# A change to a kernel

A Trainium2 kernel in Tile. Each change is traced through the code before it is run; then its result is given, and at the end why.

## The inputs

From the reference program:

~~~python
D_MODEL = 1024
BATCH = 1
SEQ = 1024
DEPTH = 1
CHUNK = 64
N_META = 16
HEAD_DIM = 64
H_FOX = 8
H_RWKV = 8
W_FOX = H_FOX * HEAD_DIM
W_RWKV = H_RWKV * HEAD_DIM
LORA_W = 64
LORA_A = 64
LORA_G = 128
N_RWKV_IN = 3 * W_RWKV + LORA_W + LORA_A + LORA_G
N_GATES = 2 * D_MODEL
N_IN = 3 * W_FOX + H_FOX + N_RWKV_IN + N_GATES
D_FF = 2816
CONV_W = 3
Q_BLOCK = 128
NORM_EPS = 1e-6
GN_EPS = HEAD_DIM * 1e-5
IN_SPLITS = (W_FOX, 2 * W_FOX, 3 * W_FOX, 3 * W_FOX + H_FOX, 3 * W_FOX + H_FOX + N_RWKV_IN)
RWKV_SPLITS = (W_RWKV, 2 * W_RWKV, 3 * W_RWKV, 3 * W_RWKV + LORA_W, 3 * W_RWKV + LORA_W + LORA_A)
kernel_name = 'hybrid_fox_rwkv7_streaming_block'
_first_inputs = setup_inputs
~~~

The reference program's inputs, by name, type and shape:

~~~text
x: float32 [1, 1024, 1024]
meta_tokens: float32 [16, 1024]
norm_mix: float32 [1, 1024]
norm_ffn: float32 [1, 1024]
w_in: float32 [1, 1024, 5384]
fox_q_norm: float32 [1, 64]
fox_k_norm: float32 [1, 64]
fox_f_bias: float32 [1, 8]
rwkv_shift_mu: float32 [1, 1792]
rwkv_w0: float32 [1, 512]
rwkv_w_up: float32 [1, 64, 512]
rwkv_a0: float32 [1, 512]
rwkv_a_up: float32 [1, 64, 512]
rwkv_g_up: float32 [1, 128, 512]
rwkv_k_k: float32 [1, 512]
rwkv_k_a: float32 [1, 512]
rwkv_r_k: float32 [1, 8, 64]
rwkv_gn_w: float32 [1, 512]
rwkv_gn_b: float32 [1, 512]
w_branch_fox: float32 [1, 512, 1024]
w_branch_rwkv: float32 [1, 512, 1024]
gate_bias: float32 [1, 2048]
w_out: float32 [1, 1024, 1024]
ffn_up: float32 [1, 1024, 5632]
ffn_conv: float32 [1, 3, 5632]
ffn_down: float32 [1, 2816, 1024]
~~~

## The kernel

This version passes the check below. Parts that the changes do not touch are left out, as marked.

~~~python
import math
from contextlib import ExitStack, nullcontext
import concourse.bass as bass
import concourse.tile as tile
from concourse import mybir
# ... lines 6 to 11 stand in the diff
PSUM = bass.MemoryType.PSUM
DRAM = bass.MemoryType.DRAM
P = 128
D = 1024
KD = 8
SEQ = 1024
N_META = 16
L = 1040
NCH = 17
LP = NCH * 64
D_FF = 2816
NORM_EPS = 1e-6
GN_EPS = 64 * 1e-5
KAPPA = math.exp(-0.5)
NP_ = 4
T0 = 14
LT = L - T0
CW = [(14, 356), (356, 698), (698, 1040)]
CF = [(16, 356), (356, 698), (698, 1040)]
GS = [4, 4, 4, 4, 3, 3]
# ... lines 32 to 38 stand in the diff
                  ("k_k", 4), ("k_a", 4), ("r_k", 4), ("gn_w", 4), ("gn_b", 4), ("gate_b", 16),
                  ("conv", 132), ("f_b", 1)):
    _PCOLS[_name] = (_n, _w)
    _n += _w
NPAR = _n
class K:
    pass
def constants(S):
    nc, A, cp = S.nc, S.A, S.cp
    par = cp.tile([P, NPAR], F32, name="par")
    nc.sync.dma_start(out=par[:], in_=A["par"])
    S.par = lambda name, i=0: par[:, _PCOLS[name][0] + i:_PCOLS[name][0] + i + 1]
    S.pr = lambda name: par[:, _PCOLS[name][0]:_PCOLS[name][0] + _PCOLS[name][1]]
    S.ident = cp.tile([P, P], F32, name="ident")
# ... lines 53 to 62 stand in the diff
    def lin(src, n, a, b):
        t = cp.tile([P, n], F32, name="lin_" + src)
        nc.gpsimd.tensor_scalar(out=t[:], in0=S.pr(src), scalar1=a, scalar2=b, op0=ALU.mult, op1=ALU.add)
        return t
# ... lines 67 to 72 stand in the diff
    S.qg8 = lin("qg", 1, 0.125, 0.0)
    S.bo = cp.tile([P, P], F32, name="bo")
    nc.sync.dma_start(out=S.bo[:], in_=A["bo"])
    S.bo64 = cp.tile([P, P], F32, name="bo64")
    nc.gpsimd.tensor_scalar(out=S.bo64[:], in0=S.bo[:], scalar1=1.0 / 64, scalar2=0.0, op0=ALU.mult, op1=ALU.add)
    S.cmask = cp.tile([P, P], F32, name="cmask")
    nc.sync.dma_start(out=S.cmask[:], in_=A["cmask"])
    amf = S.wp.tile([P, P], F32, name="amf", tag="wf", bufs=3)
    nc.sync.dma_start(out=amf[:], in_=A["amask"])
    S.identb = cp.tile([P, P], BF16, name="identb")
    nc.gpsimd.tensor_copy(out=S.identb[:], in_=S.ident[:])
    S.amask = cp.tile([P, P], BF16, name="amaskb")
    nc.gpsimd.tensor_copy(out=S.amask[:], in_=amf[:])
def stage0(S, p0):
    nc, tc = S.nc, S.tc
    S.w0 = []
    S.xhi = {}
    S.xh = [S.xp.tile([P, L + 2], F32R, name="xh", tag="x") for _ in range(KD)]
    S.xl = [S.xp.tile([P, L + 2], F32R, name="xl", tag="x") for _ in range(KD)]
    for k in range(KD):
        nc.gpsimd.memset(S.xh[k][:, 0:2].bitcast(F32), 0.0)
        nc.gpsimd.memset(S.xl[k][:, 0:2].bitcast(F32), 0.0)
    U = lambda name: p0.tile([P, 390], F32, name=name, tag="u", bufs=NU)
    xs = []
    for c, (t0, t1) in enumerate(G):
        n = t1 - t0
        if c == 0:
            tl = [p0.tile([P, 2, 384], F32, name="xt", tag=("ar", "bk")[k % 2], bufs=2) for k in range(4)]
            for k in range(4):
                nc.sync.dma_start(out=tl[k][:, :, :n], in_=S.A["xT"][:, 2 * k:2 * k + 2, t0:t1])
# ... lines 103 to 109 stand in the diff
        S.w0.append(wload(S, S.A["w_rw"][c], KD) if c < 2 else wload(S, S.A["w_rw"][c], KD, S.gp, "g", 1, 2))
    constants2(S)
    def stats(c):
        n = G[c][1] - G[c][0]
        xt = xs[c]
        sq = []
        na = 2
        for k in range(KD):
            with tc.issue_after(S.xhi[k].ins) if c == 1 else nullcontext():
                sq.append(U("sq"))
                nc.scalar.activation(out=sq[k][:, :n], in_=xt[k][:, :n], func=AF.Square)
# ... lines 121 to 137 stand in the diff
        ps = pss[c]
        n = t1 - t0
        xt = xs[c]
        for k in range(KD):
            nc.vector.scalar_tensor_tensor(out=xt[k][:, :n], in0=xt[k][:, :n], scalar=S.par("norm_mix", k),
                                           in1=ps[:, :n], op0=ALU.mult, op1=ALU.mult)
            S.xhi[k] = nc.scalar.copy(out=S.xh[k][:, 2 + t0:2 + t1], in_=xt[k][:, :n])
            nc.gpsimd.tensor_tensor(out=S.xl[k][:, 2 + t0:2 + t1], in0=xt[k][:, :n],
                                    in1=S.xh[k][:, 2 + t0:2 + t1], op=ALU.subtract)
# ... lines 147 to 155 stand in the diff
        wf = pool.tile([P, 4, P], F32, name="wf", tag=tag + "f", bufs=fb)
        nc.sync.dma_start(out=wf[:, :n], in_=src[:, h:h + n])
        wh = pool.tile([P, 4, P], F32R, name="wh", tag=tag + "h", bufs=wb)
        wl = pool.tile([P, 4, P], F32R, name="wl", tag=tag + "l", bufs=wb)
        nc.scalar.copy(out=wh[:, :n], in_=wf[:, :n])
        nc.gpsimd.tensor_tensor(out=wl[:, :n], in0=wf[:, :n], in1=wh[:, :n], op=ALU.subtract)
        for k in range(n):
            res.append((wh[:, k], wl[:, k]))
    return res
def mm3(S, ps, w, x, first=True, last=True, mark=False):
    nc = S.nc
    n = len(w)
    for k in range(n):
        (wh, wl), (xh, xl) = w[k], x[k]
        nc.tensor.matmul(ps, lhsT=wh, rhs=xh, start=first and k == 0, stop=False)
        nc.tensor.matmul(ps, lhsT=wh, rhs=xl, start=False, stop=False)
        ins = nc.tensor.matmul(ps, lhsT=wl, rhs=xh, start=False, stop=last and k == n - 1)
    if mark:
        S.last_pe = ins
# ... lines 175 to 177 left out
    S.psb = {k: v.split() for k, v in use.items()}
    S.psn = {k: 0 for k in use}
    S.half = {}
# ... lines 181 to 183 left out
def psum(S, tag):
    slots = S.psb[tag]
    n = S.psn[tag] % len(slots)
    S.psn[tag] += 1
    t = slots[n]
    if n and slots[n - 1] == t:
        return S.half[tag][:, 512:1024]
    S.half[tag] = slot(S, t, tag)
    return S.half[tag][:, 0:512]
def split(S, pool, src, tag, shape, hi_eng=None, lo_eng=None, bufs=None):
# ... lines 194 to 196 left out
    nc.scalar.copy(out=h[:], in_=src)
    (lo_eng or nc.gpsimd).tensor_tensor(out=l[:], in0=src, in1=h[:], op=ALU.subtract)
    return h, l
def rw_tile(S, pool, mt, z, w, c):
    nc = S.nc
    mu, mu1 = S.par("mu", mt), S.mu1[:, mt:mt + 1]
    t0, t1 = G[c]
# ... lines 204 to 212 stand in the diff
    x = p1.tile([P, 32, 32], F32, name="x", bufs=1)
    nc.gpsimd.memset(x[32:64], 0.0)
    for f in range(2):
        ps = psum(S, "am")
        for t in range(16):
            for k in range(2):
                nc.tensor.matmul(ps[64 * k:64 * k + n, 32 * t:32 * t + 32], lhsT=at[:, :, 32 * k + 16 * f + t],
                                 rhs=S.ident[0:64, 32 * k:32 * k + 32], start=True, stop=True)
        for k in range(2):
            r = slice(64 * k, 64 * k + n)
# ... lines 223 to 225 left out
    tmp = p1.tile([P, 240], F32, name="xm", bufs=1)
    for s in range(1, 31):
        m = 31 - s
        tv = tmp[:nl, :s * m].rearrange("p (i t) -> p i t", i=s)
# ... lines 230 to 232 left out
    for i, (t0, nt) in enumerate(((0, 11), (11, 11), (22, 10))):
        ps = psum(S, "am")
# ... lines 235 to 238 left out
        for k in range(2):
            r = slice(32 * k, 32 * k + 32)
            cp = nc.scalar.copy if (i + k) % 2 else nc.vector.tensor_copy
            cp(out=at[r, :, 32 * k + t0:32 * k + t0 + nt], in_=ps[r, :n * nt].rearrange("p (t c) -> p c t", c=n))
    hs = p1.tile([64, n, 32], F32, name="hs", bufs=1)
    nc.vector.transpose(out=hs[0:32], in_=at[0:32, :, 0:32])
    for f in range(2):
        ps = psum(S, "am")
        pv = ps.rearrange("p (h t) -> p h t", t=32)
        for j in range(16):
            nc.tensor.matmul(pv[32:64, j], lhsT=at[0:32, 16 * f + j, 32:64], rhs=hs[0:32, 16 * f + j], start=True, stop=True,
                             tile_position=(0, 32))
        nc.scalar.copy(out=hs[32:64, 16 * f:16 * f + 16], in_=pv[32:64])
    for f in range(2):
        ps = psum(S, "am")
        pv = ps.rearrange("p (h t) -> p h t", t=32)
        for j in range(16):
            nc.tensor.matmul(pv[0:32, j], lhsT=hs[32:64, 16 * f + j], rhs=at[32:64, 16 * f + j, 32:64], start=True, stop=True,
                             tile_position=(32, 0))
        nc.scalar.copy(out=at[0:32, 16 * f:16 * f + 16, 32:64], in_=pv[0:32])
    nc.sync.dma_start(out=S.t_d[p], in_=at[:])
def stage1(S):
# ... lines 261 to 271 stand in the diff
        def pads(*tiles):
            for t in tiles:
                nc.gpsimd.memset(t[:, 272:320], 0.0)
        for c in stage0(S, p1):
            t0, t1 = G[c]
            rw_tile(S, p1, 0, sg[:, t0:t1], S.w0[0], c)
            nc.scalar.activation(out=sg[:, t0:t1], in_=sg[:, t0:t1], func=AF.Tanh, scale=0.5)
# ... lines 279 to 311 stand in the diff
            nc.scalar.copy(out=g[:, :n], in_=ps[:, :n])
            nc.sync.dma_start(out=S.g_d[p, :, t0:t1], in_=g[:, :n])
            nc.gpsimd.tensor_scalar(out=sw[:, :n], in0=sw[:, :n], scalar1=0.5, scalar2=0.5, op0=ALU.mult, op1=ALU.add)
            if c == 2:
                pads(sw, tha)
            return sw, tha
        def unit(p, c, zk, zr, zv, sw, tha, at):
            pc = slice(p * P, (p + 1) * P)
            t0, t1 = G[c]
            n = t1 - t0
            nch = -(-n // 64)
            N = 64 * nch
            c0 = t0 // 64
            cs = U("cs")
            nc.vector.tensor_tensor_scan(out=cs[:, :N], data0=mask[:, :N], data1=sw[:, :N], initial=0.0, op0=ALU.mult, op1=ALU.add)
            kf = U("kf")
            nc.scalar.activation(out=kf[:, :N], in_=tha[:, :N], func=AF.Identity, scale=S.kah[:, p:p + 1], bias=S.kab[:, p:p + 1])
            nc.vector.tensor_tensor(out=kf[:, :N], in0=kf[:, :N], in1=zk[:, :N], op=ALU.mult)
            kk = U("kk")
            nc.scalar.activation(out=kk[:, :n], in_=zk[:, :n], func=AF.Square, scale=S.par("k_k", p))
            ex3 = U("ex")
# ... lines 333 to 360 stand in the diff
            nc.vector.scalar_tensor_tensor(out=kk[:, :N], in0=tha[:, :N], scalar=1.0, in1=kk[:, :N], op0=ALU.add, op1=ALU.mult)
            nc.vector.scalar_tensor_tensor(out=bk[:, :nch, 0:64], in0=v3(kk, nch), scalar=0.5, in1=v3(ei, nch), op0=ALU.mult, op1=ALU.mult)
            for b0 in range(0, nch, 3):
                nb = min(3, nch - b0)
                am = p1.tile([P, 3, 2, P], F32, name="am", bufs=2)
                for e in range(2):
                    r = slice(64 * e, 64 * e + 64)
                    ps = psum(S, "am")
                    for j in range(nb):
                        nc.tensor.matmul(ps[:, j * P:(j + 1) * P], lhsT=bk[r, b0 + j, :], rhs=ar[r, b0 + j, :], start=True, stop=True)
                    nc.vector.tensor_tensor(out=am[:, :nb, e], in0=ps[:, :nb * P].rearrange("p (c t) -> p c t", t=P),
                                            in1=S.cmask[:].unsqueeze(1).broadcast_to([P, nb, P]), op=ALU.mult)
                cc = c0 + b0
                nc.gpsimd.tensor_copy(out=at[:, 2 * cc:2 * (cc + nb)].rearrange("p (c e) t -> p c e t", e=2), in_=am[0:64, :nb, :, 0:64])
                nc.sync.dma_start(out=S.am_d[cc:cc + nb, :, 2 * p:2 * p + 2, :].rearrange("c s h t -> s c (h t)"),
                                  in_=am[:, :nb].rearrange("p c h t -> p c (h t)"))
            for b0 in range(0, nch, 3):
                ps = psum(S, "tp")
                nb = min(3, nch - b0)
# ... lines 380 to 383 left out
                nc.sync.dma_start(out=S.bkt_d[c0 + b0:c0 + b0 + nb, :, pc].rearrange("c s k -> s c k"),
                                  in_=bt[:, :nb * P].rearrange("p (b t) -> p b t", t=P))
            rk = U("rk")
            nc.vector.scalar_tensor_tensor(out=rk[:, :n], in0=zr[:, :n], scalar=S.par("r_k", p), in1=kf[:, :n], op0=ALU.mult, op1=ALU.mult)
            ps = psum(S, "aux")
            nc.tensor.matmul(ps[:, :n], lhsT=S.bo[:], rhs=rk[:, :n], start=True, stop=True)
            bon = U("bon")
            nc.vector.tensor_tensor(out=bon[:, :n], in0=ps[:, :n], in1=zv[:, :n], op=ALU.mult)
            nc.sync.dma_start(out=S.bon_d[p, :, t0:t1], in_=bon[:, :n])
            ps = psum(S, "tp")
            nb = N // P
            for j in range(-(-N // P)):
                rows = min(P, N - j * P)
                nc.tensor.transpose(ps[:rows, j * P:(j + 1) * P], zv[:, j * P:j * P + rows], S.ident[:])
            vt = U("vt")
            nc.scalar.copy(out=vt[:, :nb * P], in_=ps[:, :nb * P])
            nc.sync.dma_start(out=S.v_d[t0:t0 + nb * P, pc].rearrange("(b q) t -> q b t", q=P),
                              in_=vt[:, :nb * P].rearrange("p (b t) -> p b t", t=P))
# ... lines 402 to 418 stand in the diff
    S.nc.gpsimd.memset(uv[0:64], 0.0)
    ar = S.rp.tile([P, 4, P], F32, name="ar", bufs=2)
    S.nc.sync.dma_start(out=ar[:], in_=S.ar_d[c])
    return uv, ar
def rw_am(S, c):
    am = S.rp.tile([P, 8, P], F32, name="am", bufs=2)
    S.nc.sync.dma_start(out=am[:], in_=S.am_d[c])
    tt = S.rp.tile([64, 8, 64], F32, name="tt", bufs=2)
    S.nc.sync.dma_start(out=tt[:].rearrange("s (p e) t -> s p (e t)", p=4),
                        in_=S.t_d[:, :, 2 * c:2 * c + 2, :].rearrange("p s e t -> s p (e t)"))
    return am, tt
def rw_bkt(S, c):
    bkt = S.rp.tile([P, 4, P], F32, name="bkt", bufs=2)
    S.nc.sync.dma_start(out=bkt[:], in_=S.bkt_d[c].rearrange("s (q k) -> s q k", k=P))
    return bkt
def rw_chain(S, c):
    nc, rp = S.nc, S.rp
    if c == 0:
        S.am, S.uv, S.bkt = rw_am(S, 0), rw_uv(S, 0), rw_bkt(S, 0)
    (am, tt), (uv, ar), bkt = S.am, S.uv, S.bkt
    if c < NCH - 1:
        S.am, S.uv = rw_am(S, c + 1), rw_uv(S, c + 1)
    z = S.z
    E = lambda h: slice(64 * (h % 2), 64 * (h % 2) + 64)
    ps = psum(S, "ch")
# ... lines 444 to 447 left out
        S.last_pe = nc.tensor.matmul(pv[:, h], lhsT=am[:, h, 0:64], rhs=uv[:, h, :], start=z is None, stop=True)
# ... lines 449 to 452 left out
    ps = psum(S, "ch")
    pu = ps[0:64].rearrange("p (h v) -> p h v", v=64)
    for h in range(8):
        S.last_pe = nc.tensor.matmul(pu[:, h], lhsT=tt[:, h, :], rhs=pt[:, h, :], start=True, stop=True)
# ... lines 457 to 460 left out
    if c < NCH - 1:
        ps = psum(S, "ch")
# ... lines 463 to 468 left out
        for e in range(2):
# ... lines 470 to 474 left out
            else:
                nc.vector.tensor_tensor(out=zn[r, e::2], in0=pz[r], in1=wcb, op=ALU.mult)
        fill(S, 1)
        yield 2.5
    ps = psum(S, "ch")
    py = ps[:, :256].rearrange("p (q t) -> p q t", t=64)
    for h in range(8):
        if z is not None:
            nc.tensor.matmul(py[E(h), h // 2, :], lhsT=z[:, h, :], rhs=ar[:, h // 2, 64:128], start=True, stop=False)
        nc.tensor.matmul(py[E(h), h // 2, :], lhsT=uv[:, h, :], rhs=am[:, h, 64:128], start=z is None, stop=True)
    yt = rp.tile([P, 4, 64], F32, name="yt", bufs=1)
    nc.scalar.copy(out=yt[:], in_=py)
    n = min(64, L - 64 * c)
    nc.sync.dma_start(out=S.y_d[:, :, 64 * c:64 * c + n].rearrange("q p t -> p q t"), in_=yt[:, :, :n])
    S.z = zn
    yield 2.5
def forget(S, ap):
# ... lines 492 to 498 stand in the diff
    n = 348
    T = lambda nm, tag: ap.tile([P, n], F32, name=nm, tag=tag, bufs=1)
    fl, l, e, cr = T("fl", "k20"), T("l", "k10"), T("e", "k21"), T("cr", "k11")
    for t in (fl, l, cr):
        nc.gpsimd.memset(t[:] if t is not cr else t[:, 0:2], 0.0)
    C = [(slice(32 * c, 32 * c + 8), t0, t1) for c, (t0, t1) in enumerate(CHA)]
    for r, t0, t1 in C:
        ps = psum(S, "mm")
        for k in range(KD):
            for x in (S.xh, S.xl):
                nc.tensor.matmul(ps[0:40, :t1 - t0], lhsT=w[:, k, 0:40], rhs=x[k][:, t0 + 2:t1 + 2],
                                 start=k == 0 and x is S.xh, stop=k == KD - 1 and x is S.xl)
        nc.scalar.activation(out=fl[r, :t1 - t0], in_=ps[0:8, :t1 - t0], func=AF.Identity, bias=S.par("f_b")[0:8])
        nc.scalar.copy(out=l[r, :t1 - t0], in_=ps[32:40, :t1 - t0])
    nc.vector.tensor_tensor(out=fl[:], in0=fl[:], in1=l[:], op=ALU.add)
    w = T("w", "avt")
# ... lines 515 to 517 left out
    nc.scalar.activation(out=l[:], in_=w[:], func=AF.Ln)
    nc.vector.scalar_tensor_tensor(out=e[:], in0=w[:], scalar=-1.0, in1=e[:], op0=ALU.add, op1=ALU.subtract)
    nc.vector.reciprocal(out=w[:], in_=w[:])
    nc.vector.tensor_tensor(out=e[:], in0=e[:], in1=w[:], op=ALU.mult)
# ... lines 522 to 524 left out
    nc.vector.tensor_tensor_scan(out=e[:], data0=w[:], data1=l[:], initial=0.0, op0=ALU.mult, op1=ALU.add)
# ... lines 526 to 528 left out
    nc.vector.tensor_scalar(out=e[:], in0=e[:], scalar1=cr[:, 0:1], scalar2=cr[:, 1:2], op0=ALU.add, op1=ALU.add)
    nc.vector.tensor_scalar(out=e[:], in0=e[:], scalar1=-1.0, scalar2=None, op0=ALU.mult)
    fh = ap.tile([P, n], F32R, name="fh", tag="k11", bufs=1)
    nc.scalar.copy(out=fh[:], in_=e[:])
    nc.vector.tensor_tensor(out=l[:], in0=e[:], in1=fh[:], op=ALU.subtract)
# ... lines 534 to 545 stand in the diff
    mm3(S, ps[:, :n], w, xwin(S, t0 + 2, n), mark=True)
    fill(S, 1)
    raw = ap.tile([P, 348], F32, name="raw", bufs=2)
    nc.scalar.copy(out=raw[:, :n], in_=ps[:, :n])
# ... lines 550 to 562 stand in the diff
    wv = wload(S, S.A["w_qkv"][3 * p + 2], KD)
    vt = ap.tile([P, 9, P], F32, name="avt", bufs=1)
    for b0, (t0, t1) in zip((0, 3, 6), CV):
        ps = psum(S, "mm")
# ... lines 567 to 570 left out
        ps = psum(S, "t")
        for j in range(3):
            rows = min(P, t1 - t0 - j * P)
            nc.tensor.transpose(ps[:rows, j * P:(j + 1) * P], v[:, j * P:j * P + rows], S.ident[:])
        nb = 3 if rows == P else 2
        nc.vector.tensor_copy(out=vt[:, b0:b0 + nb], in_=ps[:, :nb * P].rearrange("p (b t) -> p b t", t=P))
        if nb < 3:
            nc.vector.tensor_copy(out=vt[:rows, b0 + nb], in_=ps[:rows, nb * P:(nb + 1) * P])
        yield 4.0
    wk = wload(S, S.A["w_qkv"][3 * p + 1], KD)
    k1 = [ap.tile([P, L], F32R, name=f"k1{e}", bufs=1) for e in range(2)]
    k2 = [ap.tile([66, L], F32R, name=f"k2{e}", bufs=1) for e in range(2)]
    for e in range(2):
# ... lines 584 to 590 stand in the diff
            nc.vector.tensor_copy(out=k1[e][o, t0:t1], in_=k1[e][r, t0:t1])
            nc.gpsimd.tensor_tensor(out=k2[e][0:64, t0:t1], in0=kn[r, :n], in1=k1[e][r, t0:t1], op=ALU.subtract)
        yield 4.2
    wq = wload(S, S.A["w_qkv"][3 * p], KD)
# ... lines 595 to 601 stand in the diff
            r = slice(64 * e, 64 * e + 64)
            nc.scalar.copy(out=q2[e][0:64, :n], in_=qn[r, :n])
            nc.vector.tensor_copy(out=q1[e][0:64, :n], in_=q2[e][0:64, :n])
            if e == 0:
                nc.gpsimd.tensor_tensor(out=q1[e][64:128, :n], in0=qn[r, :n], in1=q2[e][0:64, :n], op=ALU.subtract)
            else:
                nc.scalar.copy(out=q1[e][64:128, :n], in_=qn[r, :n])
                nc.gpsimd.tensor_tensor(out=q1[e][64:128, :n], in0=qn[r, :n], in1=q1[e][64:128, :n], op=ALU.subtract)
        return q1, q2
    order = (2, 1, 0) if p == NP_ - 1 else (0, 1, 2)
    qs = queries(order[0])
    yield 4.2
    for i, ch in enumerate(order):
        t0, t1 = CHA[ch]
        nxt = None
        if i < 2:
            nxt = queries(order[i + 1])
            yield 4.2
        of = ap.tile([P, 348], F32, name="of", bufs=2)
# ... lines 621 to 624 left out
def q_block(S, ap, b, t0, q1, q2, k1, k2, vt, of):
    nc = S.nc
    q0 = b * 116
    W = min(q0 + 116, L)
# ... lines 629 to 639 left out
    nm = ap.tile([P, 2], F32, name="nm", bufs=2)
# ... lines 641 to 652 left out
        for i, (ps, a, z) in enumerate(out):
# ... lines 654 to 663 left out
        for i, (ps, a, z) in enumerate(out):
# ... lines 665 to 672 left out
        nc.vector.reciprocal(out=linv[:nq], in_=mx[:nq, :, 0])
    else:
        nc.vector.reciprocal(out=linv[:nq], in_=ls[:nq, :, 0])
# ... lines 676 to 680 left out
    for i, (a, z, _) in enumerate(pieces):
        if i == npc - 1:
            z = W
        for g0 in range(a, z, 256):
            rows = [min(P, z - k) for k in range(g0, min(g0 + 256, z), P)]
            ps = psum(S, "t")
            for j, r in enumerate(rows):
                for e in range(2):
                    k = g0 - a + j * P
                    S.last_pe = nc.tensor.transpose(ps[:r, (2 * j + e) * 116:(2 * j + e) * 116 + nq], pb[e][i][:nq, k:k + r], S.ident[:nq, :nq])
# ... lines 691 to 693 left out
            cp = nc.vector.tensor_copy if S.ev % 2 else nc.scalar.copy
            full = sum(r == P for r in rows)
            pv = ps[:, :464].rearrange("p (b t) -> p b t", t=116)
            if full:
                cp(out=pt[:, :2 * full, :nq], in_=pv[:, :2 * full, :nq])
            if full < len(rows):
                cp(out=pt[:rows[-1], 2 * full:2 * full + 2, :nq], in_=pv[:rows[-1], 2 * full:2 * full + 2, :nq])
            for j, r in enumerate(rows):
                kb = g0 // P + j
                for e in range(2):
# ... lines 704 to 710 stand in the diff
def merge_streams(streams):
    st = [list(x) for x in streams]
    now = 0.0
    while st:
        i = min(range(len(st)), key=lambda i: st[i][0])
        try:
            st[i][0] += st[i][1] * next(st[i][2])
        except StopIteration:
            st.pop(i)
            continue
        t = min(x[0] for x in st)
        if t > now:
            yield t - now
            now = t
def gates(S):
    nc = S.nc
    for m in range(16):
        w = wload(S, S.A["w_gate"][m], KD) if m < 4 else wload(S, S.A["w_gate"][m], KD, S.gp, "g", 1, 2)
        for t0, t1 in CW:
            ps = psum(S, "gate")
            x = xwin(S, t0 + 2, 342)
            for k in range(KD):
                with S.tc.issue_after(S.last_pe.ins):
                    mm3(S, ps[:, :342], w[k:k + 1], x[k:k + 1], first=k == 0, last=k == KD - 1)
# ... lines 735 to 741 stand in the diff
    S.fl += n * 1.1
    while S.fl >= 1:
        S.fl -= 1
        next(S.gates, None)
def group_norm(S, op):
    nc = S.nc
    T = lambda name, bufs=1: op.tile([P, 342], F32, name=name, tag=name, bufs=bufs)
    for p in range(NP_):
        for t0, t1 in CW:
            o0, o1 = t0 - T0, t1 - T0
            y, bon, g = T("y", 2), T("bon", 2), T("g", 2)
# ... lines 753 to 755 left out
            ps = psum(S, "gn")
            nc.tensor.matmul(ps[:, :342], lhsT=S.bo64[:], rhs=y[:], start=True, stop=True)
            nc.vector.tensor_tensor(out=y[:], in0=y[:], in1=ps[:, :342], op=ALU.subtract)
# ... lines 759 to 770 stand in the diff
            nc.scalar.copy(out=S.orw[p][0][:, o0:o1], in_=y[:])
            nc.gpsimd.tensor_tensor(out=S.orw[p][1][:, o0:o1], in0=y[:], in1=S.orw[p][0][:, o0:o1], op=ALU.subtract)
            yield 5.0
# ... lines 774 to 780 stand in the diff
        with tc.tile_pool(name="r", bufs=1, side="right") as rp:
            S.rp = rp
            S.zb = [rp.tile([P, 8, 64], F32, name=f"zb{i}") for i in range(2)]
            for t in S.zb:
                nc.gpsimd.memset(t[:], 0.0)
            for c in range(NCH):
                yield from rw_chain(S, c)
        S.op = tc.tile_pool(name="o", bufs=1, side="right")
        op = S.op.__enter__()
        S.orw = [[op.tile([P, LT], F32R, name="orw", tag="orw", bufs=8) for _ in range(2)] for _ in range(4)]
# ... lines 791 to 794 left out
        S.q2 = [[ap.tile([66, 348], F32R, name=f"q2{i}{e}") for e in range(2)] for i in range(2)]
# ... lines 796 to 800 left out
    with tc.tile_pool(name="a", bufs=1) as ap:
        for _ in merge_streams([(0.0, 1.0, att(ap)), (0.0, 1.15, rwkv())]):
            pass
    for _ in S.gates:
        pass
def stage3(S):
    nc, tc = S.nc, S.tc
    banks(S, mm="f 0 1 2 3 4")
    with tc.tile_pool(name="of", bufs=1) as op:
        T = lambda name, bufs=1: op.tile([P, 342], F32, name=name, tag=name, bufs=bufs)
        ofox = [[op.tile([P, LT], F32R, name="ofx", tag="ofx", bufs=8) for _ in range(2)] for _ in range(4)]
        for t0, t1 in CW[::-1]:
            for p in range(NP_):
                o0, o1 = t0 - T0, t1 - T0
                y = T("y", 4)
# ... lines 816 to 819 left out
        S.mg = []
        for m in range(KD):
            h = S.xp.tile([P, LT], F32R, name="mh", tag="x")
            l = S.xp.tile([P, LT], F32R, name="ml", tag="x")
            wb = {br: wload(S, S.A["w_br"][8 * br + m], 4) for br in (1, 0)}
            sgs = {}
            for br, c in ([(1, 0), (1, 1), (1, 2), (0, 2), (0, 1), (0, 0)] if m == 0
                          else [(br, c) for c in range(3) for br in (1, 0)]):
                t0, t1 = CW[c]
                o = slice(t0 - T0, t1 - T0)
# ... lines 830 to 836 stand in the diff
                                               op0=ALU.add, op1=ALU.mult)
                if br == 0:
                    mf = sgs[1, c]
                    nc.vector.tensor_tensor(out=mf[:], in0=mf[:], in1=sg[:], op=ALU.add)
                    nc.scalar.activation(out=h[:, o], in_=mf[:], func=AF.Copy, scale=0.5)
                    nc.vector.scalar_tensor_tensor(out=l[:, o], in0=mf[:], scalar=0.5, in1=h[:, o], op0=ALU.mult, op1=ALU.subtract)
            S.mg.append((h, l))
    S.op.__exit__(None, None, None)
def stage4(S):
    nc, tc = S.nc, S.tc
    banks(S, mm="f 0 1 2 3", st="4 5 6")
    S.h2 = [S.mp.tile([P, LT], F32, name="h2", tag="h", bufs=8) for _ in range(KD)]
    S.x2 = [[S.mp.tile([P, LT], F32R, name="x2", tag="x2", bufs=16) for _ in range(2)] for _ in range(KD)]
    with tc.tile_pool(name="p4", bufs=1) as p4:
# ... lines 851 to 863 stand in the diff
        for cs in ((0, 1), (2,)):
            acc = {}
            for m in range(KD):
                w = wload(S, S.A["w_out"][m], KD)
                for c in cs:
                    t0, t1 = CW[c]
                    s = slice(t0 - T0, t1 - T0)
                    xt = p4.tile([P, 342], F32, name="xt", bufs=3)
                    nc.sync.dma_start(out=xt[:], in_=S.A["xT"][:, m, t0:t1])
                    ps = psum(S, "mm")
                    mm3(S, ps[:, :342], w, [(a[:, s], b[:, s]) for a, b in S.mg])
                    nc.vector.tensor_tensor(out=S.h2[m][:, s], in0=ps[:, :342], in1=xt[:], op=ALU.add)
                    sq = p4.tile([P, 342], F32, name="sq", bufs=2) if m else None
                    if m == 0:
                        sq = acc[c] = p4.tile([P, 342], F32, name="acc", bufs=2)
                    nc.scalar.activation(out=sq[:], in_=S.h2[m][:, s], func=AF.Square)
                    if m:
# ... lines 881 to 887 stand in the diff
    banks(S, mm="f 0 1 2 3", dn="4 5 6")
    with tc.tile_pool(name="p5", bufs=1) as p5:
        def conv(w, mt, a, z, name):
            n = z - a
            c0 = a - 2 - T0
            ps = psum(S, "mm")
            mm3(S, ps[:, :n + 2], w, [(h[:, c0:c0 + n + 2], l[:, c0:c0 + n + 2]) for h, l in S.x2])
            cw = lambda j: S.par("conv", 44 * j + mt)
            t = p5.tile([P, 344], F32, name=name, bufs=2)
            nc.scalar.activation(out=t[:, :n], in_=ps[:, 0:n], func=AF.Identity, scale=cw(0))
            nc.vector.scalar_tensor_tensor(out=t[:, :n], in0=ps[:, 1:1 + n], scalar=cw(1), in1=t[:, :n], op0=ALU.mult, op1=ALU.add)
            nc.vector.scalar_tensor_tensor(out=t[:, :n], in0=ps[:, 2:2 + n], scalar=cw(2), in1=t[:, :n], op0=ALU.mult, op1=ALU.add)
            return t
        def up(kt):
            wg = wload(S, S.A["w_up"][kt], KD)
            wv = wload(S, S.A["w_up"][22 + kt], KD)
            gh = S.xp.tile([P, SEQ], F32R, name="gh", tag="x")
# ... lines 905 to 927 left out
        kt = 0
        for gi, n in enumerate(GS):
            gs = []
            for i in range(n):
                gs.append(up(kt))
                kt += 1
                if i == 0 and pend is not None:
# ... lines 935 to 937 left out
def build(tc, A, outs):
    S = K()
    S.nc = nc = tc.nc
    S.tc, S.A = tc, A
    S.fl = 0.0
# ... lines 943 to 949 stand in the diff
        S.am_d = dp.tile([NCH, P, 8, P], F32, name="am_d")
        S.bkt_d = dp.tile([NCH, P, 512], F32, name="bkt_d")
        S.v_d = dp.tile([LP, 512], F32, name="v_d")
        S.g_d = dp.tile([4, P, L], F32, name="g_d")
        S.bon_d = dp.tile([4, P, L], F32, name="bon_d")
        S.t_d = dp.tile([4, 64, 2 * NCH, 64], F32, name="t_d")
        S.y_d = dp.tile([4, P, L], F32, name="y_d")
        S.sg_d = dp.tile([16, P, LT], F32, name="sg_d")
        S.f_d = dp.tile([8, 2, L], F32, name="f_d")
        S.of_d = dp.tile([4, P, L], F32, name="of_d")
# ... lines 960 to 972 stand in the diff
        stage4(S)
        stage5(S)
def layout(inp):
# ... lines 976 to 979 left out
    o["xT"] = np.ascontiguousarray(h.T.reshape(KD, P, L).transpose(1, 0, 2))
# ... lines 981 to 985 left out
    mu = g["rwkv_shift_mu"][0]
    order = [slice(1664, 1792), slice(1536, 1664)]
# ... lines 988 to 990 left out
    par = np.zeros((P, NPAR), np.float32)
# ... lines 992 to 1000 left out
    for nm, key in (("w0", "rwkv_w0"), ("a0", "rwkv_a0"), ("k_k", "rwkv_k_k"), ("k_a", "rwkv_k_a"),
                    ("gn_w", "rwkv_gn_w"), ("gn_b", "rwkv_gn_b"), ("gate_b", "gate_bias")):
# ... lines 1003 to 1010 left out
    bo = np.zeros((P, P), np.float32)
# ... lines 1012 to 1046 left out
~~~

## The check

Each version is built for the chip and then run in the instruction-level simulator with its race detector on. The run must end, and the outputs must be finite and agree with the reference within bounds. A version can fail by a data race, a semaphore race, a deadlock, NaN or inf, wrong values, a read of memory that it has not written, or a refusal by the build. The simulator fills memory that was never written with NaN and refuses most reads of bytes that still belong to an earlier tile. Tile gives a tile its slot at its first write; tiles of one tag take their slots in the order in which the code first writes them, while other ready work may be reordered; a deadlock over slots is found when the kernel is built.

## Change 1, to the kernel above

~~~diff
--- before.py
+++ after.py
@@ -6,6 +6,7 @@
 F32 = mybir.dt.float32
 F32R = mybir.dt.float32r
 BF16 = mybir.dt.bfloat16
+I32 = mybir.dt.int32
 AF = mybir.ActivationFunctionType
 ALU = mybir.AluOpType
 AX = mybir.AxisListType
@@ -32,7 +33,8 @@
 CHA = [(0, 348), (348, 696), (696, 1040)]
 CV = [(0, 384), (384, 768), (768, 1040)]
 G = [(0, 384), (384, 768), (768, 1040)]
-NU = 28
+NU = 15
+NZ = 10
 _PCOLS = {}
 _n = 0
 for _name, _w in (("norm_mix", 8), ("norm_ffn", 8), ("mu", 14), ("qg", 1), ("kg", 1), ("w0", 4), ("a0", 4),
@@ -53,10 +55,6 @@
     nc.sync.dma_start(out=S.ident[:], in_=A["ident"])
     S.ones = cp.tile([P, P], F32, name="ones")
     nc.vector.memset(S.ones[:], 1.0 / D)
-    S.eps = cp.tile([P, 1], F32, name="eps")
-    nc.vector.memset(S.eps[:], NORM_EPS)
-    S.geps = cp.tile([P, 1], F32, name="geps")
-    nc.vector.memset(S.geps[:], GN_EPS)
     S.wc = cp.tile([P, NCH, 4], F32, name="wc")
 def constants2(S):
     nc, A, cp = S.nc, S.A, S.cp
@@ -67,6 +65,7 @@
     S.mu1 = lin("mu", 14, -1.0, 1.0)
     S.w0h = lin("w0", 4, 0.5, 0.0)
     S.a0h = lin("a0", 4, 0.5, 0.0)
+    S.gbh = lin("gate_b", 16, 0.5, 0.0)
     S.kah = lin("k_a", 4, 0.5, 0.0)
     S.kab = cp.tile([P, 4], F32, name="kab")
     nc.gpsimd.tensor_scalar(out=S.kab[:], in0=S.pr("k_a"), scalar1=-0.5, scalar2=1.0, op0=ALU.mult, op1=ALU.add)
@@ -103,7 +102,7 @@
             xs.append([tl[k // 2][:, k % 2] for k in range(KD)])
             constants(S)
         else:
-            tl = [U("xt") for _ in range(KD)]
+            tl = [U("xt") if c == 1 else p0.tile([P, 384], F32, name="xt", tag="z", bufs=NZ) for _ in range(KD)]
             for k in range(KD):
                 nc.sync.dma_start(out=tl[k][:, :n], in_=S.A["xT"][:, k, t0:t1])
             xs.append(tl)
@@ -121,17 +120,7 @@
                 if k >= na:
                     nc.vector.tensor_tensor(out=sq[k % na][:, :n], in0=sq[k % na][:, :n], in1=sq[k][:, :n], op=ALU.add)
         ps = psum(S, "aux")
-        blk = [(a, min(P, n - a)) for a in range(0, n, P)]
-        for j, (a, m) in enumerate(blk):
-            for k in range(na):
-                nc.tensor.matmul(ps[:m, j:j + 1], lhsT=sq[k][:, a:a + m], rhs=S.ones[:, 0:1], start=k == 0, stop=k == na - 1)
-        r = p0.tile([P, 3], F32, name="r", bufs=2)
-        for j, m in ((slice(0, 2), P), (slice(2, 3), blk[2][1])):
-            nc.scalar.activation(out=r[:m, j], in_=ps[:m, j], func=AF.Sqrt, bias=S.eps[:m])
-            nc.vector.reciprocal(out=r[:m, j], in_=r[:m, j])
-        ps = psum(S, "tp")
-        for j, (a, m) in enumerate(blk):
-            nc.tensor.matmul(ps[:, a:a + m], lhsT=r[:m, j:j + 1].broadcast_to([m, P]), rhs=S.ident[:m, :m], start=True, stop=True)
+        rsqrt_rows(S, p0, ps, sq[:na], n, S.ones[:, 0:1], 1, eps=NORM_EPS)
         return ps
     pss = [stats(0)]
     for c, (t0, t1) in enumerate(G):
@@ -147,9 +136,10 @@
         if c == 0:
             pss += [stats(1), stats(2)]
         yield c
-def wload(S, src, kt, pool=None, tag="w", fb=3, wb=4):
+def wload(S, src, kt, pool=None, tag="w", fb=3, wb=None):
     nc = S.nc
     pool = pool or S.wp
+    wb = wb or S.wb
     res = []
     for h in range(0, kt, 4):
         n = min(4, kt - h)
@@ -204,9 +194,8 @@
     n = t1 - t0
     ps = psum(S, "mm")
     mm3(S, ps[:, :n + 2], w, xwin(S, t0, n + 2), mark=True)
-    t = pool.tile([P, 384], F32, name="zt", bufs=2)
-    nc.scalar.activation(out=t[:, :n], in_=ps[:, 2:2 + n], func=AF.Identity, scale=mu1)
-    nc.vector.scalar_tensor_tensor(out=z, in0=ps[:, 1:1 + n], scalar=mu, in1=t[:, :n], op0=ALU.mult, op1=ALU.add)
+    nc.scalar.activation(out=z, in_=ps[:, 2:2 + n], func=AF.Identity, scale=mu1)
+    nc.vector.scalar_tensor_tensor(out=z, in0=ps[:, 1:1 + n], scalar=mu, in1=z, op0=ALU.mult, op1=ALU.add)
 def solve(S, p1, p, at):
     nc = S.nc
     n = 2 * NCH
@@ -261,11 +250,12 @@
     nc, tc = S.nc, S.tc
     with tc.tile_pool(name="p1", bufs=1) as p1:
         U = lambda name: p1.tile([P, 390], F32, name=name, tag="u", bufs=NU)
+        Z = lambda name: p1.tile([P, 384], F32, name=name, tag="z", bufs=NZ)
         v3 = lambda t, nc_: t[:, :64 * nc_].rearrange("p (c t) -> p c t", t=64)
         mask = p1.tile([P, 384], BF16, name="smask")
         nc.gpsimd.memset(mask[:], 1.0)
         nc.gpsimd.memset(mask[:].rearrange("p (c t) -> p c t", t=64)[:, :, 0:1], 0.0)
-        tc.keep_in_program_order(nc.scalar.preload_act_table_set("sqrt_and_others"))
+        tc.keep_in_program_order(nc.scalar.preload_act_table_set("exp_and_others"))
         sg = p1.tile([P, L], F32, name="sgt")
         wa = p1.tile([P, L], F32, name="wa")
         zk0 = []
@@ -279,33 +269,34 @@
             nc.gpsimd.tensor_scalar(out=sg[:, t0:t1], in0=sg[:, t0:t1], scalar1=0.5, scalar2=0.5, op0=ALU.mult, op1=ALU.add)
             rw_tile(S, p1, 1, wa[:, t0:t1], S.w0[1], c)
             nc.scalar.activation(out=wa[0:64, t0:t1], in_=wa[0:64, t0:t1], func=AF.Tanh)
-            zk0.append(U("zk"))
+            zk0.append(Z("zk"))
             rw_tile(S, p1, 2, zk0[c][:, :t1 - t0], S.w0[2], c)
         pads(zk0[2])
         lup, gup = [p1.tile([P, 512], F32, name=n) for n in ("lup", "gup")]
         nc.sync.dma_start(out=lup[:], in_=S.A["lup"])
         nc.sync.dma_start(out=gup[:], in_=S.A["gup"])
-        def proj(p, i):
-            w = wload(S, S.A["w_rw"][2 + 3 * p + i], KD)
-            z = []
-            for c, (t0, t1) in enumerate(G):
-                z.append(U(("zk", "zr", "zv")[i]))
-                rw_tile(S, p1, 2 + 3 * p + i, z[c][:, :t1 - t0], w, c)
-            pads(z[2])
+        def proj(p, c):
+            t0, t1 = G[c]
+            if c == 0:
+                S.wz = [wload(S, S.A["w_rw"][2 + 3 * p + i], KD) for i in range(1 if p == 0 else 0, 3)]
+            z = [zk0[c]] if p == 0 else []
+            for i in range(len(z), 3):
+                z.append(Z(("zk", "zr", "zv")[i]))
+                rw_tile(S, p1, 2 + 3 * p + i, z[i][:, :t1 - t0], S.wz[i - (p == 0)], c)
+            if c == 2:
+                pads(*z[p == 0:])
             return z
         def lora(p, c):
             pc = slice(p * P, (p + 1) * P)
             t0, t1 = G[c]
             n = t1 - t0
-            sw, tha = U("sw"), U("tha")
+            sw, tha = Z("sw"), Z("tha")
             ps = psum(S, "aux")
             nc.tensor.matmul(ps[:, :n], lhsT=lup[0:64, pc], rhs=wa[0:64, t0:t1], start=True, stop=True)
-            with tc.issue_after(S.last_exp.ins) if p else nullcontext():
-                nc.scalar.activation(out=sw[:, :n], in_=ps[:, :n], func=AF.Tanh, scale=0.5, bias=S.w0h[:, p:p + 1])
+            nc.scalar.activation(out=sw[:, :n], in_=ps[:, :n], func=AF.Tanh, scale=0.5, bias=S.w0h[:, p:p + 1])
             ps = psum(S, "aux")
             nc.tensor.matmul(ps[:, :n], lhsT=lup[64:128, pc], rhs=wa[64:128, t0:t1], start=True, stop=True)
-            with tc.issue_after(S.last_exp.ins) if p else nullcontext():
-                S.th = nc.scalar.activation(out=tha[:, :n], in_=ps[:, :n], func=AF.Tanh, scale=0.5, bias=S.a0h[:, p:p + 1])
+            nc.scalar.activation(out=tha[:, :n], in_=ps[:, :n], func=AF.Tanh, scale=0.5, bias=S.a0h[:, p:p + 1])
             ps = psum(S, "aux")
             nc.tensor.matmul(ps[:, :n], lhsT=gup[:, pc], rhs=sg[:, t0:t1], start=True, stop=True)
             g = U("g")
@@ -333,28 +324,19 @@
             ex = ex3[:, :65 * nch].rearrange("p (c t) -> p c t", t=65)
             ei = U("ei")
             nc.gpsimd.memset(ex[:, :, 0:1], 1.0)
-            with tc.issue_after(S.ld.ins):
-                nc.scalar.activation(out=ex[:, :, 1:65], in_=v3(cs, nch), func=AF.Exp, scale=-KAPPA)
-                nc.scalar.activation(out=ei[:, :N], in_=cs[:, :N], func=AF.Exp, scale=KAPPA)
+            nc.scalar.activation(out=ex[:, :, 1:65], in_=v3(cs, nch), func=AF.Exp, scale=-KAPPA)
+            nc.scalar.activation(out=ei[:, :N], in_=cs[:, :N], func=AF.Exp, scale=KAPPA)
             nc.gpsimd.tensor_copy(out=S.wc[:, c0:c0 + nch, p:p + 1], in_=ex[:, :, 64:65])
             ar = p1.tile([P, 6, P], F32, name="ar", bufs=2)
             bk = p1.tile([P, 6, P], F32, name="bk", bufs=2)
-            ps = psum(S, "aux")
-            nc.tensor.matmul(ps[:, :n], lhsT=S.bo[:], rhs=kk[:, :n], start=True, stop=True)
-            inv = U("inv")
-            tn = U("tn")
-            ss = U("ss")
-            nc.vector.tensor_scalar(out=ss[:, :n], in0=ps[:, :n], scalar1=1e-24, scalar2=None, op0=ALU.max)
-            with tc.issue_after(S.ld.ins):
-                nc.scalar.activation(out=inv[:, :n], in_=ss[:, :n], func=AF.Ln)
-                S.last_exp = nc.scalar.activation(out=inv[:, :n], in_=inv[:, :n], func=AF.Exp, scale=-0.5)
-            newton_rsqrt(nc, inv[:, :n], ss[:, :n], 0.0, tn[:, :n])
-            if c == 2:
-                nc.gpsimd.memset(inv[:, n:N], 1.0)
+            inv = psum(S, "aux")
+            rsqrt_rows(S, p1, inv, [kk], n, S.bo[:, 0:P:64], 2, floor=1e-24)
             nc.gpsimd.tensor_tensor(out=ar[:, :nch, 64:128], in0=v3(zr, nch), in1=ex[:, :, 1:65], op=ALU.mult)
             nc.vector.tensor_tensor(out=bk[:, :nch, 64:128], in0=v3(kf, nch), in1=v3(ei, nch), op=ALU.mult)
             kk = U("kk")
-            nc.vector.scalar_tensor_tensor(out=kk[:, :N], in0=zk[:, :N], scalar=S.par("k_k", p), in1=inv[:, :N], op0=ALU.mult, op1=ALU.mult)
+            if n < N:
+                nc.gpsimd.memset(kk[:, n:N], 0.0)
+            nc.vector.scalar_tensor_tensor(out=kk[:, :n], in0=zk[:, :n], scalar=S.par("k_k", p), in1=inv[:, :n], op0=ALU.mult, op1=ALU.mult)
             nc.vector.scalar_tensor_tensor(out=ar[:, :nch, 0:64], in0=v3(kk, nch), scalar=-1.0, in1=ex[:, :, 0:64],
                                            op0=ALU.mult, op1=ALU.mult)
             nc.sync.dma_start(out=S.ar_d[c0:c0 + nch, :, p, :].rearrange("c q t -> q c t"), in_=ar[:, :nch])
@@ -402,17 +384,21 @@
             if rows < P:
                 nc.scalar.copy(out=vt[:rows, nb * P:(nb + 1) * P], in_=ps[:rows, nb * P:(nb + 1) * P])
                 nc.sync.dma_start(out=S.v_d[t0 + nb * P:t0 + N, pc], in_=vt[:rows, nb * P:(nb + 1) * P])
-        for p in range(NP_):
-            zk = proj(p, 0) if p else zk0
-            zr = proj(p, 1)
-            lo = [lora(p, c) for c in range(3)]
-            with tc.issue_after(S.th.ins):
-                S.ld = nc.scalar.preload_act_table_set("natural_log_exp_and_others")
-            zv = proj(p, 2)
-            at = p1.tile([64, 2 * NCH, 64], F32, name="at", bufs=2)
-            for c in range(3):
-                unit(p, c, zk[c], zr[c], zv[c], *lo[c], at)
-            solve(S, p1, p, at)
+        steps = [(p, c) for p in range(NP_) for c in range(3)]
+        def ahead(p, c):
+            return proj(p, c), lora(p, c)
+        ats = {}
+        nxt = ahead(0, 0)
+        for i, (p, c) in enumerate(steps):
+            (z, lo) = nxt
+            if c == 0:
+                ats[p] = p1.tile([64, 2 * NCH, 64], F32, name="at", bufs=2)
+            unit(p, c, *z, *lo, ats[p])
+            if c == 0 and p:
+                solve(S, p1, p - 1, ats[p - 1])
+            if i + 1 < len(steps):
+                nxt = ahead(*steps[i + 1])
+        solve(S, p1, NP_ - 1, ats[NP_ - 1])
 def rw_uv(S, c):
     uv = S.rp.tile([P, 8, 64], F32, name="uv", bufs=2)
     S.nc.sync.dma_start(out=uv[64:128], in_=S.v_d[64 * c:64 * c + 64].rearrange("t (h v) -> t h v", v=64))
@@ -492,7 +478,7 @@
     nc = S.nc
     wf = S.wp.tile([P, 8, 8], F32, name="wfg", tag="wf", bufs=3)
     nc.sync.dma_start(out=wf[:], in_=S.A["w_f"])
-    w = S.wp.tile([P, 8, 64], F32R, name="wfh", tag="wh", bufs=4)
+    w = S.wp.tile([P, 8, 64], F32R, name="wfh", tag="wh", bufs=S.wb)
     nc.gpsimd.memset(w[:].bitcast(F32), 0.0)
     nc.scalar.copy(out=w[:, :, 0:8], in_=wf[:])
     nc.gpsimd.tensor_tensor(out=w[:, :, 32:40], in0=wf[:], in1=w[:, :, 0:8], op=ALU.subtract)
@@ -534,12 +520,34 @@
     for i, t in enumerate((fh[:].bitcast(F32), l[:])):
         for r, t0, t1 in C:
             nc.sync.dma_start(out=S.f_d[:, i, t0:t1], in_=t[r, :t1 - t0])
-def newton_rsqrt(nc, r, v, eps, tmp):
-    nc.vector.tensor_tensor(out=tmp, in0=r, in1=r, op=ALU.mult)
-    nc.vector.scalar_tensor_tensor(out=tmp, in0=v, scalar=eps, in1=tmp, op0=ALU.add, op1=ALU.mult)
-    nc.vector.tensor_scalar(out=tmp, in0=tmp, scalar1=-0.5, scalar2=1.5, op0=ALU.mult, op1=ALU.add)
-    nc.vector.tensor_tensor(out=r, in0=r, in1=tmp, op=ALU.mult)
-def qk_chunk(S, ap, w, gain, t0, t1, newton):
+def rsqrt_rows(S, pool, ps, sq, n, ind, w, eps=None, floor=None):
+    nc = S.nc
+    nb = -(-n // P)
+    while n % nb:
+        nb += 1
+    m = n // nb
+    o = 496
+    for j in range(nb):
+        for i, q in enumerate(sq):
+            nc.tensor.matmul(ps[:m, o + w * j:o + w * j + w], lhsT=q[:, j * m:j * m + m], rhs=ind, start=i == 0, stop=i == len(sq) - 1)
+    W = w * nb
+    vt, yt, tt = [pool.tile([P, 8], F32, name=nm, bufs=2) for nm in ("rv", "ry", "rt")]
+    v, y, t = vt[:m, :W], yt[:m, :W], tt[:m, :W]
+    if eps is not None:
+        nc.vector.tensor_scalar(out=v, in0=ps[:m, o:o + W], scalar1=eps, scalar2=None, op0=ALU.add)
+    else:
+        nc.vector.tensor_scalar(out=v, in0=ps[:m, o:o + W], scalar1=floor, scalar2=None, op0=ALU.max)
+    nc.vector.tensor_scalar(out=y.bitcast(I32), in0=v.bitcast(I32), scalar1=-0.5, scalar2=1597463007.0, op0=ALU.mult, op1=ALU.add)
+    for _ in range(4):
+        nc.vector.tensor_tensor(out=t, in0=v, in1=y, op=ALU.mult)
+        nc.vector.scalar_tensor_tensor(out=t, in0=t, scalar=-0.5, in1=y, op0=ALU.mult, op1=ALU.mult)
+        nc.vector.scalar_tensor_tensor(out=y, in0=t, scalar=1.5, in1=y, op0=ALU.add, op1=ALU.mult)
+    for j in range(nb):
+        for i in range(w):
+            r = P // w
+            l = yt[:m, w * j + i:w * j + i + 1].broadcast_to([m, r])
+            nc.tensor.matmul(ps[i * r:(i + 1) * r, j * m:(j + 1) * m], lhsT=l, rhs=S.ident[:m, :m], start=True, stop=True)
+def qk_chunk(S, ap, w, gain, t0, t1):
     nc = S.nc
     n = t1 - t0
     ps = psum(S, "mm")
@@ -550,13 +558,8 @@
     sq = ap.tile([P, 348], F32, name="sq", bufs=1)
     nc.scalar.activation(out=sq[:, :n], in_=ps[:, :n], func=AF.Square)
     pm = psum(S, "o")
-    nc.tensor.matmul(pm[:, :n], lhsT=S.bo64[:], rhs=sq[:, :n], start=True, stop=True)
-    r = ap.tile([P, 348], F32, name="rq", bufs=1)
-    nc.scalar.activation(out=r[:, :n], in_=pm[:, :n], func=AF.Ln, bias=S.eps[:])
-    nc.scalar.activation(out=r[:, :n], in_=r[:, :n], func=AF.Exp, scale=-0.5)
-    if newton:
-        newton_rsqrt(nc, r[:, :n], pm[:, :n], NORM_EPS, ap.tile([P, 348], F32, name="rq2", tag="sq", bufs=1)[:, :n])
-    nc.vector.scalar_tensor_tensor(out=raw[:, :n], in0=raw[:, :n], scalar=gain, in1=r[:, :n], op0=ALU.mult, op1=ALU.mult)
+    rsqrt_rows(S, ap, pm, [sq], n, S.bo64[:, 0:P:64], 2, eps=NORM_EPS)
+    nc.vector.scalar_tensor_tensor(out=raw[:, :n], in0=raw[:, :n], scalar=gain, in1=pm[:, :n], op0=ALU.mult, op1=ALU.mult)
     return raw
 def attention(S, ap, p):
     nc = S.nc
@@ -584,7 +587,7 @@
         nc.gpsimd.dma_start(out=k2[e][64:66, :], in_=S.f_d[2 * p + e])
     for t0, t1 in CHA:
         n = t1 - t0
-        kn = qk_chunk(S, ap, wk, S.par("kg"), t0, t1, True)
+        kn = qk_chunk(S, ap, wk, S.par("kg"), t0, t1)
         for e in range(2):
             r, o = slice(64 * e, 64 * e + 64), slice(64 - 64 * e, 128 - 64 * e)
             nc.scalar.copy(out=k1[e][r, t0:t1], in_=kn[r, :n])
@@ -595,7 +598,7 @@
     def queries(ch):
         t0, t1 = CHA[ch]
         n = t1 - t0
-        qn = qk_chunk(S, ap, wq, S.qg8[:], t0, t1, False)
+        qn = qk_chunk(S, ap, wq, S.qg8[:], t0, t1)
         q1 = [ap.tile([P, 348], F32R, name=f"q1{e}", bufs=2) for e in range(2)]
         q2 = [S.q2[(3 * p + ch) % 2][e] for e in range(2)]
         for e in range(2):
@@ -704,7 +707,7 @@
                     S.last_pe = nc.tensor.matmul(po[64 * e:64 * e + 64, :nq], lhsT=vt[:r, kb, 64 * e:64 * e + 64],
                                      rhs=pt[:r, 2 * j + e, :nq], start=kb == 0, stop=kb == last)
             yield 1.0
-    lb = ap.tile([P, 116], F32, name="lb", tag="rq", bufs=1)
+    lb = ap.tile([P, 116], F32, name="lb", bufs=1)
     nc.scalar.copy(out=lb[:, :nq], in_=po[:, 128:128 + nq])
     nc.vector.tensor_tensor(out=of[:, qs], in0=po[:, :nq], in1=lb[:, :nq], op=ALU.mult)
     yield 0.3
@@ -735,7 +738,7 @@
                 if k < KD - 1:
                     yield
             sg = S.gp.tile([P, 342], F32, name="sg", bufs=1)
-            nc.scalar.activation(out=sg[:], in_=ps[:, :342], func=AF.Identity, bias=S.par("gate_b", m))
+            nc.scalar.activation(out=sg[:], in_=ps[:, :342], func=AF.Tanh, scale=0.5, bias=S.gbh[:, m:m + 1])
             nc.sync.dma_start(out=S.sg_d[m, :, t0 - T0:t1 - T0], in_=sg[:])
             yield
 def fill(S, n):
@@ -759,12 +762,8 @@
             sq = T("sq", 2)
             nc.scalar.activation(out=sq[:], in_=y[:], func=AF.Square)
             ps = psum(S, "gn")
-            nc.tensor.matmul(ps[:, :342], lhsT=S.bo64[:], rhs=sq[:], start=True, stop=True)
-            r = T("r", 2)
-            nc.scalar.activation(out=r[:], in_=ps[:, :342], func=AF.Ln, bias=S.geps[:])
-            nc.scalar.activation(out=r[:], in_=r[:], func=AF.Exp, scale=-0.5)
-            newton_rsqrt(nc, r[:], ps[:, :342], GN_EPS, sq[:])
-            nc.vector.tensor_tensor(out=y[:], in0=y[:], in1=r[:], op=ALU.mult)
+            rsqrt_rows(S, op, ps, [sq], 342, S.bo64[:, 0:P:64], 2, eps=GN_EPS)
+            nc.vector.tensor_tensor(out=y[:], in0=y[:], in1=ps[:, :342], op=ALU.mult)
             nc.scalar.activation(out=y[:], in_=y[:], func=AF.Identity, scale=S.par("gn_w", p), bias=S.par("gn_b", p))
             nc.gpsimd.tensor_tensor(out=y[:], in0=y[:], in1=bon[:], op=ALU.add)
             nc.vector.tensor_tensor(out=y[:], in0=y[:], in1=g[:], op=ALU.mult)
@@ -774,7 +773,6 @@
 def stage2(S):
     nc, tc = S.nc, S.tc
     banks(S, mm="S M", t="t", o="o", rp="rc", ch="rc", gn="rc", gate="f")
-    tc.keep_in_program_order(nc.scalar.preload_act_table_set("natural_log_exp_and_others"))
     S.z = None
     S.ev = 0
     def rwkv():
@@ -830,7 +828,6 @@
                 ot = (ofox, S.orw)[br]
                 sg = sgs[br, c] = T("sg", 12)
                 nc.sync.dma_start(out=sg[:], in_=S.sg_d[8 * br + m, :, o])
-                nc.scalar.activation(out=sg[:], in_=sg[:], func=AF.Tanh, scale=0.5)
                 ps = psum(S, "mm")
                 mm3(S, ps[:, :342], wb[br], [(ot[k][0][:, o], ot[k][1][:, o]) for k in range(4)])
                 nc.vector.scalar_tensor_tensor(out=sg[:], in0=sg[:], scalar=1.0, in1=ps[:, :342],
@@ -851,13 +848,9 @@
         def norm(c, st):
             t0, t1 = CW[c]
             s = slice(t0 - T0, t1 - T0)
-            r = p4.tile([P, 342], F32, name="r", bufs=2)
-            nc.scalar.activation(out=r[:], in_=st[:, :342], func=AF.Ln, bias=S.eps[:])
-            nc.scalar.activation(out=r[:], in_=r[:], func=AF.Exp, scale=-0.5)
-            newton_rsqrt(nc, r[:], st[:, :342], NORM_EPS, p4.tile([P, 342], F32, name="r2", bufs=2)[:])
             for m in range(KD):
                 x = p4.tile([P, 342], F32, name="x", bufs=3)
-                nc.vector.scalar_tensor_tensor(out=x[:], in0=S.h2[m][:, s], scalar=S.par("norm_ffn", m), in1=r[:], op0=ALU.mult, op1=ALU.mult)
+                nc.vector.scalar_tensor_tensor(out=x[:], in0=S.h2[m][:, s], scalar=S.par("norm_ffn", m), in1=st[:, :342], op0=ALU.mult, op1=ALU.mult)
                 h, l = S.x2[m]
                 nc.scalar.copy(out=h[:, s], in_=x[:])
                 (nc.gpsimd if m in (3, 7) else nc.vector).tensor_tensor(out=l[:, s], in0=x[:], in1=h[:, s], op=ALU.subtract)
@@ -881,7 +874,7 @@
                         nc.vector.tensor_tensor(out=acc[c][:], in0=acc[c][:], in1=sq[:], op=ALU.add)
             for c in cs:
                 st = psum(S, "st")
-                nc.tensor.matmul(st[:, :342], lhsT=S.ones[:], rhs=acc[c][:], start=True, stop=True)
+                rsqrt_rows(S, p4, st, [acc[c][:]], 342, S.ones[:, 0:1], 1, eps=NORM_EPS)
                 norm(c, st)
 def stage5(S):
     nc, tc = S.nc, S.tc
@@ -943,7 +936,6 @@
     with ExitStack() as ctx:
         cp = ctx.enter_context(tc.tile_pool(name="cst", bufs=1))
         dp = ctx.enter_context(tc.tile_pool(name="dram", bufs=1, space=DRAM))
-        S.wp = ctx.enter_context(tc.tile_pool(name="w", bufs=1))
         S.xp = ctx.enter_context(tc.tile_pool(name="x", bufs=16))
         S.cp = cp
         S.ar_d = dp.tile([NCH, P, 4, P], F32, name="ar_d")
@@ -960,13 +952,16 @@
         S.pf = ctx.enter_context(tc.tile_pool(name="psf", bufs=1, space=PSUM))
         S.outT = outs
         with tc.tile_pool(name="gp", bufs=1) as S.gp:
-            with tc.tile_pool(name="ps1", bufs=1, space=PSUM) as S.pp:
+            S.wb = 6
+            with tc.tile_pool(name="w1", bufs=1) as S.wp, tc.tile_pool(name="ps1", bufs=1, space=PSUM) as S.pp:
                 banks(S, mm="0 1 2", aux="3 4", am="5 6", tp="5 6", gate="f")
                 S.gates = gates(S)
                 stage1(S)
                 fill(S, 84)
-            with tc.tile_pool(name="ps2", bufs=1, space=PSUM) as S.pp:
+            S.wb = 4
+            with tc.tile_pool(name="w2", bufs=1) as S.wp, tc.tile_pool(name="ps2", bufs=1, space=PSUM) as S.pp:
                 stage2(S)
+        S.wp = ctx.enter_context(tc.tile_pool(name="w3", bufs=1))
         S.pp = ctx.enter_context(tc.tile_pool(name="ps", bufs=1, space=PSUM))
         stage3(S)
         S.mp = ctx.enter_context(tc.tile_pool(name="mf", bufs=1))
~~~

### Trace

1. Hunks, in order.
 - I32 added. NU 28→15, new NZ=10. `S.eps` and `S.geps` dropped, `S.gbh` added.
 - stage0: xt of c=2 moves to tag "z"; the statistics go through `rsqrt_rows` in an "aux" bank.
 - `wload`: `wb` defaults to `S.wb`. `rw_tile`: tag "zt" gone, z is updated in place.
 - stage1: zk/zr/zv/sw/tha move to tag "z"; proj and lora run one step ahead; solve(p-1) runs after unit(p,0); table preload and issue_after edges change; inv lives in PSUM.
 - `rsqrt_rows` replaces `newton_rsqrt` in qk_chunk, group_norm and stage4. Tag "rq" goes, "lb" gets its own tag.
 - gates: Tanh moves before the store to `sg_d`; stage3 drops it.
 - build: one pool "w" becomes w1 (stage1, wb=6), w2 (stage2, wb=4) and w3 (later).

2. `rsqrt_rows` shapes. n=384: nb=3, m=128. n=272: 272%3=2, so nb=4, m=68. n=348: 3×116. n=344: 4×86. n=342: 3×114. With w=2 the widest sum block is 8 columns, 496..503, inside 512 and clear of the result columns 0..383. Each column group has its own `start=i == 0` and ends before the next one starts, so clearing the bank's bits loses nothing.

3. Does the result land on the right rows? `lhsT=l` is y broadcast to [m, r] and rhs is `S.ident[:m, :m]`, so out[q,t]=y[t]. For w=2 the outputs start at partitions 0 and 64. Indicator columns 0 and 64 of bo/bo64 select the two heads. The layout holds.

4. Seed: `scalar1=-0.5, scalar2=1597463007.0` on int32 views. The Trainium skill's VectorE page says integers are converted to fp32 and are exact only below 2^24. The loss is about 64 of 2^23 mantissa steps, harmless for a seed with four Newton steps after it. For v=1e-24 the bits are about 3.9e8 and the result about 1.4e9, below 2^31. The three update lines compute y(1.5-0.5vy²). Finite and accurate.

5. "aux" has banks 3 and 4. stats(0) takes 3, stats(1) takes 4, stats(2) takes 3 again. pss[0] is last read in the c=0 loop, before `pss += [stats(1), stats(2)]`. lora's first aux is bank 4, after pss[1] was read. In unit, `inv` and the later rk product use the two banks in turn. No slot cycle here.

6. Tag "z", 10 slots. xt of c=2 takes 8, zk0[0] and zk0[1] take 2. zk0[2] waits for an xt, whose last reads precede `yield c` for c=2. p=0: three zk0 plus zr, zv, sw, tha make 7; ahead(0,1) adds 4, but unit(0,0) stands before it and frees five. For p≥1, 5 per step, two steps, 10. It fits.

7. Tag "u", 15 slots: 8 xt of c=1 leave 7 for the squares, of which two stay live per stats. In unit roughly seven are live (cs, kf, kk, ex, ei, second kk, rk). Every reuse waits on earlier code.

8. Pads. `pads(*z[p == 0:])` skips zk0, which `pads(zk0[2])` covered. `kk[:, n:N]` is memset when 272<320. `inv[:, :n]` in PSUM is read only by nc.vector. No unwritten read.

9. Weights in stage1: three wloads of two halves fill wh=6 for p≥1; the old six are last used in proj(p-1,2), earlier in code. p=0 takes 4 after w0's 4; the w0 uses precede. `at` bufs=2: at[2] needs solve(0), which is placed after unit(1,0). Both close.

10. Space in stage1, bytes: constants 4368; x 16×4168=66688; gp 11608; w1 6144+24576=30720; p1: u 23400, z 15360, mask 768, sg+wa 8320, lup+gup 4096, ar+bk 12288, am 6144, at 17408, x 4096, xm 960, hs 4352, rsqrt tiles 192 = 97384. About 2 KB remain before padding (about 0.5 KB for x and u); it fits as far as printed tiles show.

11. Does anything allocated in w1 outlive w1? `S.gates = gates(S)` is made in stage1 and lives on into stage2. Its line `w = wload(S, S.A["w_gate"][m], KD) if m < 4 else ... S.gp` takes m<4 from `S.wp`, formerly a pool for the whole kernel, now w1 during `fill(S, 84)`.

12. Count. fill adds 84×1.1=92.4, so 92 calls of `next`. One window yields 7 times inside k plus once at its end, 8; three windows make 24 per m. 92=3×24+20: m=3, third window (calls 89..96), stopped after k=3. Groups k=4..7 of m=3 are still to run, with `w[4:8]`, the second-half wh/wl tiles of w1.

13. Could another fill in stage1 move the stop beyond 96? No printed line of stage1 calls fill; some lines of solve and unit are left out and are not guessed at. On printed lines m=3 is unfinished when `with tc.tile_pool(name="w1"...)` closes. PSUM bank "f" and gp are outer pools, so only the weights are caught.

14. What follows in stage2. w2 opens over the space of w1. forget and attention write "wf", "wh", "wl" of w2 there. A release depends on all accessors of its tile, so those w1 tiles are free only after gate groups k=4..7. These are traced at stage2's fills, under `issue_after(S.last_pe.ins)`. In qk_chunk `mm3(..., mark=True)` sets `S.last_pe` just before `fill(S, 1)`, and that matmul reads weights in w2. A gate matmul of m=3 behind such a matmul on TensorE then needs w2's loads, which need w1's space, which needs that gate matmul: a cycle. If the release were instead fixed at the pool's exit, the same read would meet bytes of a w2 tile.

15. Remaining places. Tanh in gates with `S.gbh` is 0.5·(x+b), then stage3 uses sg+1 and scale 0.5: the same value as before. qk_chunk's `pm` in "o" is consumed before queries returns. stage4's `st` bank is read by norm, then freed. Ln in forget needs another table set, which is loaded before the activation that needs it. These hold.

16. Weighing. The arithmetic, tags and PSUM use close. The one fault is the gate weights of m=3, taken from w1 and read after w1 closes. It is independent of scheduling, apart from unseen fill calls. The forecast is that the build finds instructions waiting on each other over w1's space; a stale read is the second candidate.

Verdict before the run: it deadlocks (chance of passing: 34 in 100).

### Result

The version deadlocked.

~~~text
DeadlockException: Deadlock detected!
Tile wf_5787 (needed by I-5788, InstDMACopy from kernel.py::147) is waiting for a slot of tag 'gf' of pool 'gp' (bufs=1); all of that tag's slots are held by wf_5781.
Tile wh_5783 (needed by I-5785, InstTensorCopy from kernel.py::150) is waiting for a slot of tag 'gh' of pool 'gp' (bufs=2); all of that tag's slots are held by wh_5002, wh_5008.
Tile gate_5012 (needed by I-5013, InstMatmult from kernel.py::160) is waiting for a slot of tag 'f' of pool 'psf' (bufs=1); all of that tag's slots are held by gate_4710.
If the tiles on a line above must be live at the same time, raise bufs= for their tag or give some of them another tag.
  line 1037, in kernel: with _tile.TileContext(nc, schedule_with_timeline_sim=True) as tc:
~~~

## Trying a fix

Steps 11 to 14 found it. gate_4710 is m=3's third window, cut off in w1; gate_5012 with wh_5002 and wh_5008 is m=4, and wf_5781, wf_5787 and wh_5783 are m=5, queued behind it. Weights used across the pool boundary must come from gp.

~~~diff
--- before.py
+++ after.py
@@ -729,5 +729,5 @@
     nc = S.nc
     for m in range(16):
-        w = wload(S, S.A["w_gate"][m], KD) if m < 4 else wload(S, S.A["w_gate"][m], KD, S.gp, "g", 1, 2)
+        w = wload(S, S.A["w_gate"][m], KD) if m < 3 else wload(S, S.A["w_gate"][m], KD, S.gp, "g", 1, 2)
         for t0, t1 in CW:
             ps = psum(S, "gate")
~~~

The first three gate tiles end at call 72 of 92, so nothing in w1 is read after it closes; m=3 crosses in gp, which outlives both pools. Its two halves fill tag "gh" exactly, after the stage0 weights of that tag are done. No tile is added, so the space totals stay. The remaining risk is a fault that the deadlock hid: the integer seed, a tight space total, or an order in the left-out lines. Chance of passing: 77 in 100.

The patched version passed the check.

The pass confirms that m=3's weights in w1 closed the cycle; it was not run on a chip. The patch cures the fault. In return m=4's weights now wait for m=3's in tags "gf", "gh" and "gl". It is not the only cure: weights that cross may come from any pool that stays open, and on the printed lines `fill(S, 88)` would give 96 calls and end m=3 inside w1, though neither was run.

## Why change 1 failed

The deciding rule is Tile's documented one: a tile's release depends on all its accessors, also those traced after its pool's `with` block has closed. Before the change, the pool "w" was opened on `ctx` for the whole kernel, so stage2's weights waited only for single slots of its tags, never for the room of a closed pool. Which w2 tile waited for w1's room is not shown, since the message names no wait for pool space.

On a chip. The build stops while the instructions are being ordered, so no program exists and nothing reaches a chip.

The trace in hindsight. The forecast was right. Steps 11 and 12 decided it, and their recount holds: 92 calls are 3×24+20, inside calls 89..96 of m=3's last window. Step 13 rested on left-out lines of stage1, and step 14's claim that the w2 work "is traced ahead of them" on the left-out body of `att`. The deadlock settles the choice between a cycle and a stale read. That the patched version passes also clears, for this check, the doubts about tags, seed, PSUM columns and space.

To carry over. When a pool's lifetime is cut to one stage, count where each generator that outlives the stage stands at the pool's close, and see whether a remaining instruction reads a tile of that pool. If one does, it must be able to run without waiting, through its operands or its engine's order, for a tile that takes the pool's room.
